# A change to a kernel

A Trainium2 kernel in Tile. Each change is traced through the code before it is run; then its result is given, and at the end why.

## The inputs

From the reference program:

~~~python
D_MODEL = 1024
BATCH = 1
SEQ = 256
DEPTH = 1
N_HEADS = 8
HEAD_DIM = 64
ATTN_WIDTH = N_HEADS * HEAD_DIM
MOBA_BLOCK = 256
MOBA_TOPK = 3
Q_CHUNK = 64
ROPE_THETA = 500000.0
ROT_DIM = HEAD_DIM // 4
CONV_GROUPS = 8
CONV_WIDTH = 512
CONV_K = 3
D_FF = 2816
FFN_CONV_K = 3
GATE_WIDTH = 2 * D_MODEL
IN_WIDTH = 3 * ATTN_WIDTH + 3 * CONV_WIDTH + GATE_WIDTH
DEEPNORM_ALPHA = (2.0 * DEPTH) ** 0.25
DEEPNORM_BETA = (8.0 * DEPTH) ** -0.25
LN_EPS = 1e-5
kernel_name = "hybrid_moba_shortconv_convffn_deepnorm"
_drawn_inputs = setup_inputs
def setup_inputs(seed: int = 0) -> dict:
    key = jax.random.key(seed)
    ks = jax.random.split(key, 16)
    f32 = jnp.float32
    nrm = lambda k, shape, s: jax.random.normal(k, shape, f32) * s
    return {
        "x": jax.random.normal(ks[0], (BATCH, SEQ, D_MODEL), f32),
        "positions": jnp.broadcast_to(jnp.arange(SEQ, dtype=jnp.int32), (BATCH, SEQ)),
        "w_in": nrm(ks[1], (DEPTH, D_MODEL, IN_WIDTH), D_MODEL ** -0.5),
        "b_gate": nrm(ks[2], (DEPTH, GATE_WIDTH), 0.1),
        "w_attn_out": nrm(ks[3], (DEPTH, ATTN_WIDTH, D_MODEL), ATTN_WIDTH ** -0.5),
        "conv_w_mix": nrm(ks[4], (DEPTH, CONV_K, CONV_WIDTH), CONV_K ** -0.5),
        "w_conv_out": nrm(ks[5], (DEPTH, CONV_WIDTH, D_MODEL), CONV_WIDTH ** -0.5),
        "w_o": nrm(ks[6], (DEPTH, D_MODEL, D_MODEL), DEEPNORM_BETA * D_MODEL ** -0.5),
        "ln1_g": 1.0 + nrm(ks[7], (DEPTH, D_MODEL), 0.02),
        "ln1_b": nrm(ks[8], (DEPTH, D_MODEL), 0.02),
        "w_up": nrm(ks[9], (DEPTH, D_MODEL, 2 * D_FF), D_MODEL ** -0.5),
        "conv_w_ffn": nrm(ks[10], (DEPTH, FFN_CONV_K, 2 * D_FF), FFN_CONV_K ** -0.5),
        "w_down": nrm(ks[11], (DEPTH, D_FF, D_MODEL), DEEPNORM_BETA * D_FF ** -0.5),
        "ln2_g": 1.0 + nrm(ks[12], (DEPTH, D_MODEL), 0.02),
        "ln2_b": nrm(ks[13], (DEPTH, D_MODEL), 0.02),
    }
def setup_inputs(seed=0):
    import zlib
    import numpy as np
    out = dict(_drawn_inputs(seed))
    spreads = {}
    factors = {'b_gate': 5.188, 'ln1_g': 2.749, 'ln1_b': 2.867, 'ln2_g': 2.891, 'ln2_b': 2.747}
    for name, (base, spread) in spreads.items():
        noise = np.random.default_rng([zlib.crc32(name.encode()), seed]).standard_normal(out[name].shape)
        drawn = base * np.exp(spread * noise) if base else spread * noise
        out[name] = __import__('jax').numpy.asarray(drawn.astype(out[name].dtype))
    for name, factor in factors.items():
        out[name] = (out[name] * factor).astype(out[name].dtype)
    return out
~~~

## The kernel

This version passes the check below.

~~~python
import math
from contextlib import ExitStack
import concourse.bass as bass
import concourse.tile as tile
from concourse import mybir
from concourse._compat import with_exitstack
F32 = mybir.dt.float32
F32R = mybir.dt.float32r
BF16 = mybir.dt.bfloat16
I32 = mybir.dt.int32
AF = mybir.ActivationFunctionType
ALU = mybir.AluOpType
P = 128
S = 256
D = 1024
KT = D // P
H = 8
HD = 64
AW = 512
CW = 512
DFF = 2816
NP = DFF // P
ALPHA = 2.0 ** 0.25
EPS = 1e-5
SCALE = 1.0 / math.sqrt(HD)
NEG = -1e30
INV_FREQ = [1.0, 0.1939227432012558, 0.03760603070259094, 0.007292664609849453,
            0.0014142135623842478, 0.00027424818836152554, 5.318295734468848e-05,
            1.0313385246263351e-05]
TWO_PI = 6.283185307179586
PI_LO = 3.1415925
MAGIC = 12582912.0
def two_pi_parts(n, bits):
    parts, rest = [], TWO_PI
    for _ in range(n):
        e = math.floor(math.log2(rest))
        q = 2.0 ** (e - bits + 1)
        c = math.floor(rest / q) * q
        parts.append(c)
        rest -= c
    parts.append(rest)
    return parts
CHUNK = 2048
PIECES = {0: (0, 256, 768, 1280, 1792), 1: (0, 768, 1792)}
OFF_B, OFF_C, OFF_H, OFF_G = 3 * AW, 3 * AW + CW, 3 * AW + 2 * CW, 3 * AW + 3 * CW
TAIL = 8
def plan():
    chunks, units, first = [], [], {}
    def chunk(*us):
        c, off = len(chunks), 0
        chunks.append([])
        for k, n, blocks in us:
            chunks[c].append(len(units))
            units.append((c, off, k, n, blocks))
            off += k * n
        assert off <= CHUNK
    def mark(name):
        first[name] = len(units)
    def cols(w, c0):
        chunk(*[(8, P, [(w, 0, 8, c0 + u * P, c0 + (u + 1) * P)]) for u in range(2)])
    def rows(w, k):
        chunk(*[(1, D, [(w, k + u, k + u + 1, 0, D)]) for u in range(2)])
    mark("qkv")
    for k in range(KT):
        chunk((1, S, [("xT", k, k + 1, 0, S)]),
              (2, 512, [("w_in", k, k + 1, 0, 1024)]),
              (1, 512, [("w_in", k, k + 1, 1024, 1536)]))
    for pr in range(2):
        for off in (OFF_H, OFF_C, OFF_B):
            mark((off, pr))
            cols("w_in", off + pr * 256)
    for pr in range(8):
        mark(("g", pr))
        cols("w_in", OFF_G + pr * 256)
    for half in range(2):
        for nm in ("ao", "co"):
            mark((nm, half))
            chunk(*[(4, 256, [(nm, 0, 4, half * 512 + u * 256, half * 512 + u * 256 + 256)]) for u in range(2)])
    mark("wo")
    for k in range(0, 8, 2):
        rows("w_o", k)
    mark("up0")
    for half in range(2):
        chunk(*[(2, 512, [("w_up", k, k + 1, c, c + 256) for k in (4 * half + 2 * u, 4 * half + 2 * u + 1)
                          for c in (0, DFF)]) for u in range(2)])
    for c in range(1, NP // 2):
        mark(("ug", c))
        cols("w_up", c * 256)
        mark(("uv", c))
        cols("w_up", DFF + c * 256)
        d = c - 1
        if 0 <= 2 * d < NP - TAIL:
            mark(("dn", d))
            rows("w_dn", 2 * d)
    for d in range((NP - TAIL) // 2, NP // 2):
        if ("dn", d) not in first:
            mark(("dn", d))
            rows("w_dn", 2 * d)
    return chunks, units, first
def transfers(chunks, units):
    out, at = [], 0
    for c, us in enumerate(chunks):
        end = units[us[-1]][1] + units[us[-1]][2] * units[us[-1]][3]
        cuts = PIECES.get(c, (0, end))
        assert cuts[-1] == end
        out.append([])
        for a, b in zip(cuts, cuts[1:]):
            out[c].append((a, b, at))
            at += P * (b - a)
    return out
@with_exitstack
def layer_kernel(ctx: ExitStack, tc: tile.TileContext, x, wpack, cpack, ln1_g, ln1_b, ln2_g, ln2_b, out):
    nc = tc.nc
    cst = ctx.enter_context(tc.tile_pool(name="cst", bufs=1))
    big = ctx.enter_context(tc.tile_pool(name="big", bufs=1))
    wp = ctx.enter_context(tc.tile_pool(name="wp", bufs=1))
    tmp = ctx.enter_context(tc.tile_pool(name="tmp", bufs=1))
    dram = ctx.enter_context(tc.tile_pool(name="dram", bufs=1, space=bass.MemoryType.DRAM))
    psum = ctx.enter_context(tc.tile_pool(name="psum", bufs=4, space=bass.MemoryType.PSUM))
    single = ExitStack()
    ps_pool = single.enter_context(tc.tile_pool(name="ps", bufs=4, space=bass.MemoryType.PSUM))
    ctx.enter_context(tc.manual_schedule())
    def acc_bank(name):
        return psum.tile([P, 512], F32, tag="acc", name=name)
    def ps_bank(name):
        return ps_pool.tile([P, 512], F32, tag="ps", name=name)
    def scratch(shape, name, bufs=None, tag="scr"):
        return tmp.tile(shape, F32, tag=tag, name=name, bufs=bufs or 6)
    RAW_BUFS, HL_BUFS = 3, 9
    chunks, plan_units, U = plan()
    blocks = transfers(chunks, plan_units)
    units = [dict(chunk=c, off=off, shape=(k, n), h=None, l=None) for c, off, k, n, _ in plan_units]
    raws = []
    XR_CHUNK = 24
    xr = {}
    def issue_dma(c):
        while len(raws) <= c and len(raws) < len(chunks):
            i = len(raws)
            t = wp.tile([P, CHUNK], F32, tag="raw", name=f"raw{i}", bufs=RAW_BUFS)
            raws.append(t)
            for a, b, off in blocks[i]:
                nc.sync.dma_start(t[:, a:b], wpack[off:off + P * (b - a)].rearrange("(p n) -> p n", p=P))
            if i == XR_CHUNK:
                xr["t"] = big.tile([P, 2, D], F32, tag="x", name="xr")
                nc.sync.dma_start(xr["t"], x[0].rearrange("(t p) d -> p t d", p=P))
    def alloc(u, part, tag):
        k, n = units[u]["shape"]
        units[u][part] = wp.tile([P, k, n], F32R, tag=tag, name=f"{tag}{u}", bufs=HL_BUFS)
    def split_start(u):
        issue_dma(units[u]["chunk"] + RAW_BUFS - 1)
        alloc(u, "h", "wh")
        alloc(u, "l", "wl")
    def split_h(u):
        issue_dma(units[u]["chunk"] + RAW_BUFS - 1)
        alloc(u, "h", "wh")
        nc.scalar.activation(units[u]["h"], raw_of(u), AF.Copy)
    def split_l(u):
        alloc(u, "l", "wl")
        nc.vector.tensor_tensor(units[u]["l"], raw_of(u), units[u]["h"].bitcast(F32), op=ALU.subtract)
    def raw_of(u):
        un = units[u]
        k, n = un["shape"]
        return raws[un["chunk"]][:, un["off"]:un["off"] + k * n].rearrange("p (k n) -> p k n", k=k)
    def split_part(u, k0, k1, eng=None):
        un = units[u]
        hl_split(un["h"][:, k0:k1], un["l"][:, k0:k1], raw_of(u)[:, k0:k1], eng)
    def split(u, eng=None):
        if u < len(units) and units[u]["h"] is None:
            split_start(u)
            split_part(u, 0, units[u]["shape"][0], eng)
    def hl_split(h, l, src, eng=None):
        nc.scalar.activation(h, src, AF.Copy)
        (eng or nc.vector).tensor_tensor(l, src, h.bitcast(F32), op=ALU.subtract)
    zeros = cst.tile([P, P], BF16, name="zeros")
    nc.vector.memset(zeros, 0.0)
    ident = cst.tile([P, P], F32, name="ident")
    nc.gpsimd.memset(ident, 0.0)
    nc.gpsimd.affine_select(out=ident, in_=ident, compare_op=ALU.not_equal, fill=1.0, base=0,
                            pattern=[[-1, P]], channel_multiplier=1)
    issue_dma(1)
    warm = ps_bank("warm")
    def warm_up(n):
        for i in range(n):
            nc.tensor.matmul(warm[:, 0:P], zeros, zeros, start=True, stop=True)
    warm_up(34)
    mask = cst.tile([P, 384], F32, name="mask")
    nc.gpsimd.memset(mask, 0.0)
    nc.gpsimd.affine_select(out=mask[:, 256:384], in_=mask[:, 256:384], compare_op=ALU.is_ge, fill=NEG, base=0,
                            pattern=[[-1, P]], channel_multiplier=1)
    nc.gpsimd.affine_select(out=mask[:, 0:128], in_=mask[:, 0:128], compare_op=ALU.is_ge, fill=NEG, base=0,
                            pattern=[[-1, P]], channel_multiplier=1)
    MASK = [mask[:, 0:128], mask[:, 128:384]]
    PCOL = [slice(0, 128), slice(128, 384)]
    neghalf = cst.tile([P, 1], F32, name="neghalf")
    nc.gpsimd.memset(neghalf, -0.5)
    neghalf2 = cst.tile([P, 1], F32, name="neghalf2")
    invf = cst.tile([P, 8], F32, name="invf")
    for i, f in enumerate(INV_FREQ):
        nc.gpsimd.memset(invf[:, i:i + 1], f)
    consts = cst.tile([P, 162], F32, name="consts")
    nc.sync.dma_start(consts, cpack)
    posi = consts[:, 160:162].bitcast(I32)
    xT = big.tile([P, KT, 2, S], F32R, tag="xT", name="xT")
    xh, xl = xT[:, :, 0], xT[:, :, 1]
    def w_ffn(tap, j):
        return consts[:, tap * 44 + j:tap * 44 + j + 1]
    def bias_gate(j):
        return consts[:, 132 + j:133 + j]
    def w_mix(tap, j):
        return consts[:, 148 + tap * 4 + j:149 + tap * 4 + j]
    cs = cst.tile([P, 2, 2, 8], F32, name="cs")
    def rope_tables():
        posf = cst.tile([P, 2], F32, name="posf")
        nc.vector.tensor_copy(posf, posi)
        ang = cst.tile([P, 2, 8], F32, name="ang")
        nc.vector.tensor_tensor(ang, posf[:, :, None].to_broadcast([P, 2, 8]),
                                invf[:, None, :].to_broadcast([P, 2, 8]), op=ALU.mult)
        n = cst.tile([P, 2, 2, 8], F32, name="nrev")
        r = cst.tile([P, 2, 2, 8], F32, name="rrem")
        for f, ph in ((0, 0.25), (1, 0.0)):
            nc.vector.tensor_scalar(n[:, f], ang, 1.0 / TWO_PI, ph, op0=ALU.mult, op1=ALU.add)
        nc.vector.tensor_scalar(n, n, MAGIC, MAGIC, op0=ALU.add, op1=ALU.subtract)
        parts = two_pi_parts(6, 4)
        for f in range(2):
            nc.vector.scalar_tensor_tensor(r[:, f], n[:, f], -parts[0], ang, op0=ALU.mult, op1=ALU.add)
        for c in parts[1:]:
            nc.vector.scalar_tensor_tensor(r, n, -c, r, op0=ALU.mult, op1=ALU.add)
        nc.vector.tensor_scalar(r[:, 0], r[:, 0], math.pi / 2, None, op0=ALU.add)
        nc.vector.tensor_scalar(r, r, PI_LO, -PI_LO, op0=ALU.min, op1=ALU.max)
        nc.scalar.activation(cs, r, AF.Sin)
    def mm3(o, ah, al, bh, bl, start, stop):
        nc.tensor.matmul(o, ah, bh, start=start, stop=False)
        nc.tensor.matmul(o, ah, bl, start=False, stop=False)
        nc.tensor.matmul(o, al, bh, start=False, stop=stop)
    def unit_rows(u, k0, banks, ah, al, first, last, ts=(0, 1)):
        un = units[u]
        nk = un["shape"][0]
        for t in ts:
            for k in range(nk):
                mm3(banks[t], ah[:, k0 + k, t * P:(t + 1) * P], al[:, k0 + k, t * P:(t + 1) * P],
                    un["h"][:, k, :], un["l"][:, k, :], first and k == 0, last and k == nk - 1)
    def unit_cols(u, o, bh, bl, n0=0):
        un = units[u]
        nk = un["shape"][0]
        for k in range(nk):
            wh, wl = un["h"][:, k, n0:n0 + P], un["l"][:, k, n0:n0 + P]
            nc.tensor.matmul(o, wh, bh[:, k, :], start=k == 0, stop=False)
            nc.tensor.matmul(o, wh, bl[:, k, :], start=False, stop=False)
            nc.tensor.matmul(o, wl, bh[:, k, :], start=False, stop=k == nk - 1)
    def unit_cols_wide(u, bank, b):
        un = units[u]
        nk = un["h"].shape[1]
        for k in range(nk):
            nc.tensor.matmul(bank, un["h"][:, k, :], b[:, k].rearrange("p a s -> p (a s)"), start=k == 0, stop=False)
        for k in range(nk):
            nc.tensor.matmul(bank[:, 0:S], un["l"][:, k, :], b[:, k, 0], start=False, stop=k == nk - 1)
    LA = 4
    cur = {"u": 0}
    def ahead(u):
        for v in range(cur["u"], u + LA + 1):
            split(v)
        cur["u"] = max(cur["u"], u + LA + 1)
    qk = big.tile([P, 2, 2, AW], F32, tag="rows", name="qk")
    qkT = big.tile([P, 2, KT, S], F32R, tag="b16", name="qkT")
    vpt = big.tile([P, 3584], F32R, tag="c16", name="vpt")
    vp = vpt[:, 0:2048].rearrange("p (a t n) -> p a t n", a=2, t=2)
    PT = vpt[:, 2048:3584].rearrange("p (a j n) -> p a j n", a=2, j=2)
    yT = big.tile([P, 2, 4, S], F32R, tag="e8", name="yT")
    def rope(t):
        xv = qk[:, t].rearrange("p a (h d) -> p (a h) d", d=HD)[:, :, 0:16].rearrange("p h (i f) -> p h i f", i=2)
        a = scratch([P, 16, 2, 8], f"ra{t}")
        b = scratch([P, 16, 2, 8], f"rb{t}")
        co = cs[:, 0, t][:, None, None, :].to_broadcast([P, 16, 2, 8])
        si = cs[:, 1, t][:, None, None, :].to_broadcast([P, 16, 2, 8])
        nc.vector.tensor_tensor(a, xv, co, op=ALU.mult)
        nc.vector.tensor_tensor(b, xv, si, op=ALU.mult)
        nc.vector.tensor_tensor(xv[:, :, 0, :], a[:, :, 0, :], b[:, :, 1, :], op=ALU.subtract)
        nc.vector.tensor_tensor(xv[:, :, 1, :], a[:, :, 1, :], b[:, :, 0, :], op=ALU.add)
    def turn(squares, src, blocks, home, at):
        n = blocks * 32
        nc.vector.transpose(squares.rearrange("p q (b r) -> p b q r", r=32),
                            src.rearrange("p (b q r) -> p b q r", q=4, r=32))
        for i in range(4):
            nc.gpsimd.dma_start(home[:, :, at + i, 0:n].rearrange("q c n -> c q n"), squares[32 * i:32 * i + 32])
    def turned(dst, home):
        nc.gpsimd.dma_start(dst, home.rearrange("q c i n -> (q c) (i n)"))
    qk_home = dram.tile([4, 32, 8, 256], F32, name="qk_home")
    qk_squares = big.tile([P, 2, 4, 256], F32, tag="d8", name="qk_squares")
    qk_turned = big.tile([P, 2048], F32, tag="x", name="qk_turned")
    p_home = [dram.tile([4, 32, 4, 192], F32, name=f"p_home{p}") for p in range(4)]
    BIG = {}
    def qk_turn(t):
        turn(qk_squares[:, t], qk[:, t].rearrange("p a n -> p (a n)"), 8, qk_home, 4 * t)
        if t == 1:
            turned(qk_turned, qk_home)
    def qk_hl(p):
        b = slice(p, p + 5, 4)
        out = qkT.rearrange("p a b (i r) -> p a b i r", r=32)
        hl_split(out[:, 0, b], out[:, 1, b],
                 qk_turned.rearrange("p (i b r) -> p b i r", b=8, r=32)[:, b])
    SB, SM, PR = {}, {}, {}
    def scores(p):
        SB[p] = [ps_bank(f"s{p}_{j}") for j in range(2)]
        for t in range(2):
            n = (t + 1) * P
            for a, b in ((0, 0), (0, 1), (1, 0)):
                for j in range(2):
                    hs = slice(j * HD, (j + 1) * HD)
                    nc.tensor.matmul(SB[p][j][:, t * 256:t * 256 + n], qkT[hs, a, p, t * P:(t + 1) * P],
                                     qkT[hs, b, 4 + p, 0:n], start=a + b == 0, stop=a == 1)
    def masked(p):
        st = tmp.tile([P, 16], F32, tag="st", name=f"st{p}", bufs=4)
        sm = scratch([P, 2, 384], f"sm{p}", tag="pr", bufs=4)
        for t in range(2):
            for j in range(2):
                nc.vector.tensor_tensor_reduce(
                    out=sm[:, j, PCOL[t]], in0=SB[p][j][:, t * 256:t * 256 + P * (t + 1)], in1=MASK[t], scale=SCALE,
                    scalar=-3.0e38, op0=ALU.add, op1=ALU.max, accum_out=st[:, 2 * t + j:2 * t + j + 1])
        nc.vector.tensor_scalar(st[:, 4:8], st[:, 0:4], -1.0, None, op0=ALU.mult)
        SM[p] = (sm, st)
    def exps(p):
        sm, st = SM[p]
        for t in range(2):
            for j in range(2):
                i = 2 * t + j
                nc.scalar.activation(sm[:, j, PCOL[t]], sm[:, j, PCOL[t]], AF.Exp, bias=st[:, 4 + i:5 + i],
                                     accum_out=st[:, 8 + i:9 + i])
        PR[p] = (sm, st)
    def normalize(p):
        pr, st = PR[p]
        nc.vector.reciprocal(st[:, 12:16], st[:, 8:12])
        for t in range(2):
            for j in range(2):
                i = 2 * t + j
                nc.vector.tensor_scalar(pr[:, j, PCOL[t]], pr[:, j, PCOL[t]], st[:, 12 + i:13 + i], None, op0=ALU.mult)
    def probs_turn(p):
        if "squares" not in BIG:
            BIG["squares"] = big.tile([P, 2, 4, 192], F32, tag="x", name="p_squares")
        pr = PR[p][0].rearrange("p j n -> p (j n)")
        turn(BIG["squares"][:, p % 2], pr, 6, p_home[p], 0)
        turned(pr, p_home[p])
    def probs_hl(p):
        out = PT.rearrange("p a j (b i r) -> p a (j b) i r", i=4, r=32)
        pr = PR[p][0].rearrange("p j n -> p (j n)")
        hl_split(out[:, 0], out[:, 1], pr.rearrange("p (i b r) -> p b i r", i=4, r=32))
    def attend(p):
        b = ps_bank(f"av{p}")
        vs = slice(p * P, (p + 1) * P)
        mm3(b, vp[:, 0, 0, vs], vp[:, 1, 0, vs], PT[:, 0, :, 0:256], PT[:, 1, :, 0:256], True, False)
        late = b.rearrange("p (j q) -> p j q", j=2)[:, :, 128:256]
        mm3(late, vp[:, 0, 1, vs], vp[:, 1, 1, vs], PT[:, 0, :, 256:384], PT[:, 1, :, 256:384], False, True)
        PR[p, "o"] = b
    def attend_hl(p):
        if "aT" not in BIG:
            BIG["aT"] = big.tile([P, 2, 4, S], F32R, tag="d8", name="aT")
        aT = BIG["aT"]
        for j in range(2):
            hs = slice(j * HD, (j + 1) * HD)
            hl_split(aT[hs, 0, p, :], aT[hs, 1, p, :], PR[p, "o"][hs, j * 256:(j + 1) * 256])
    after = {}
    def at(u, f, *a):
        after.setdefault(u, []).append((f, a))
    def run(u):
        for f, a in after.pop(u, []):
            f(*a)
    def evac_rows(i, banks):
        for t in range(2):
            nc.scalar.activation(qk[:, t, i, :], banks[t], AF.Copy)
    def evac_v(banks):
        for t in range(2):
            hl_split(vp[:, 0, t], vp[:, 1, t], banks[t])
    C0 = U[(OFF_H, 0)]
    for t in range(2):
        at(C0, rope, t)
        at(C0, qk_turn, t)
    for p in range(4):
        at(C0 + 3 + p // 2, qk_hl, p)
    for p in range(4):
        s = C0 + 4 + 3 * p
        at(s, scores, p)
        at(s + 1, masked, p)
        at(s + 2, exps, p)
        at(s + 3, normalize, p)
        at(s + 3, probs_turn, p)
        s = C0 + 9 + 4 * p
        at(s + 1, probs_hl, p)
        at(s + 3, attend, p)
        at(s + 4, attend_hl, p)
    def x_split(k):
        issue_dma(k + RAW_BUFS - 1)
        hl_split(xh[:, k, :], xl[:, k, :], raws[k][:, 0:S])
    def qkv_split(k):
        if k < KT:
            x_split(k)
            u = U["qkv"] + 3 * k + 1
            if k < 3:
                split_start(u)
                split_part(u, 0, 1)
                split_part(u, 1, 2)
            split(u)
            split(u + 1)
    def qkv_weights(k, m):
        ua, ub = (units[U["qkv"] + 3 * k + 1 + e] for e in range(2))
        return (ub["h"][:, 0, :], ub["l"][:, 0, :]) if m == 2 else (ua["h"][:, m, :], ua["l"][:, m, :])
    banks = [[acc_bank(f"{m}{t}") for t in range(2)] for m in "qk"] + [[ps_bank(f"v{t}") for t in range(2)]]
    def qkv_passes(k, m, ts, ps):
        wh, wl = qkv_weights(k, m)
        for t in ts:
            for p in ps:
                nc.tensor.matmul(banks[m][t], (xl if p == 2 else xh)[:, k, t * P:(t + 1) * P], wl if p == 1 else wh,
                                 start=k == 0 and p == 0, stop=k == KT - 1 and p == 2)
    split_start(1)
    issue_dma(RAW_BUFS - 1)
    nc.vector.tensor_copy(xh[:, 0, :], raws[0][:, 0:S])
    nc.vector.tensor_tensor(xl[:, 0, :], raws[0][:, 0:S], xh[:, 0, :].bitcast(F32), op=ALU.subtract)
    w0, wh0, wl0 = raw_of(1), units[1]["h"], units[1]["l"]
    nc.vector.tensor_copy(wh0[:, 0], w0[:, 0])
    qkv_passes(0, 0, (0, 1), (0, 2))
    nc.vector.tensor_tensor(wl0[:, 0], w0[:, 0], wh0[:, 0].bitcast(F32), op=ALU.subtract)
    qkv_passes(0, 0, (0, 1), (1,))
    split_part(1, 1, 2)
    qkv_passes(0, 1, (0, 1), (0, 2, 1))
    split(2)
    qkv_passes(0, 2, (0, 1), (0, 2, 1))
    qkv_split(1)
    qkv_split(2)
    for k in range(1, KT):
        for m in range(3):
            if k >= KT - 2 and m < 2:
                split(C0 + 2 * (k - KT + 2) + m)
            qkv_passes(k, m, (0, 1), (0, 1, 2))
            if k == KT - 1:
                if m < 2:
                    evac_rows(m, banks[m])
                else:
                    evac_v(banks[m])
        qkv_split(k + 2)
        if k == 2:
            rope_tables()
    cur["u"] = C0 + 4
    CB = {}
    def conv1(pr):
        h = scratch([P, 2, S], f"ch{pr}")
        nc.scalar.activation(h, CB["h", pr], AF.Copy)
        z = scratch([P, 2, S + 2], f"z{pr}", tag="z", bufs=1)
        nc.vector.memset(z[:, :, 0:2], 0.0)
        nc.vector.tensor_tensor(z[:, :, 2:S + 2], CB["c", pr], h, op=ALU.mult)
        CB["z", pr] = z
    def conv2(pr):
        z = CB["z", pr]
        t = scratch([P, 2, S], f"ct{pr}")
        for e in range(2):
            nc.scalar.activation(t[:, e], z[:, e, 2:S + 2], AF.Copy, scale=w_mix(2, 2 * pr + e))
        for e in range(2):
            for tap in (1, 0):
                nc.vector.scalar_tensor_tensor(t[:, e], z[:, e, tap:S + tap], w_mix(tap, 2 * pr + e), t[:, e],
                                               op0=ALU.mult, op1=ALU.add)
        CB["t", pr] = t
    def conv3(pr):
        t = CB["t", pr]
        nc.vector.tensor_tensor(t, CB["b", pr], t, op=ALU.mult)
        hl_split(yT[:, 0, 2 * pr:2 * pr + 2, :], yT[:, 1, 2 * pr:2 * pr + 2, :], t)
    for pr in range(2):
        at(U[(OFF_B, pr)], conv1, pr)
        at(U[(OFF_B, pr)] + 1, conv2, pr)
        at(U[(OFF_B, pr)] + 2, conv3, pr)
        for nm, off in (("h", OFF_H), ("c", OFF_C), ("b", OFF_B)):
            bank = acc_bank(f"{nm}{pr}")
            CB[nm, pr] = bank.rearrange("p (e t) -> p e t", e=2)
            for e in range(2):
                u = U[(off, pr)] + e
                ahead(u)
                unit_cols(u, bank[:, e * 256:(e + 1) * 256], xh, xl)
                run(u)
    GB = {}
    gates = None
    def gate(j):
        nc.scalar.activation(gates[:, j % 8, j // 8, :], GB.pop(("s", j)), AF.Sigmoid, bias=bias_gate(j))
    def gate_sum(j):
        bank = GB.pop(j)
        g = scratch([P, S], f"gs{j}")
        nc.scalar.activation(g, bank[:, S:2 * S], AF.Copy)
        nc.vector.tensor_tensor(g, bank[:, 0:S], g, op=ALU.add)
        GB["s", j] = g
    for j in range(16):
        at(U[("g", 0)] + max(j, 1), gate_sum, j)
        at(U[("g", 0)] + max(j + 1, 2), gate, j)
    for j in range(16):
        u = U[("g", 0)] + j
        ahead(u)
        GB[j] = acc_bank(f"g{j}")
        unit_cols_wide(u, GB[j], xT)
        if gates is None:
            gates = big.tile([P, 8, 2, S], F32, tag="b16", name="gates")
        run(u)
    run(U[("g", 0)] + 16)
    assert not after, list(after)
    ln1 = big.tile([P, 2, D], F32, tag="d8", name="ln1")
    for i, g in enumerate((ln1_g, ln1_b)):
        nc.gpsimd.dma_start(ln1[:, i, :], bass.AP(tensor=g.tensor, offset=g.offset, ap=[[0, P], [1, D]]))
    mT = big.tile([P, 2, KT, S], F32R, tag="c16", name="mT")
    M = {}
    def mix(i, bank):
        t = scratch([P, 2, S], f"m{i}")
        nc.vector.tensor_tensor(t, gates[:, i], bank.rearrange("p (a t) -> p a t", a=2), op=ALU.mult)
        nc.vector.tensor_tensor(t[:, 0], t[:, 0], t[:, 1], op=ALU.add)
        M[i] = t[:, 0]
    def mix_hl(i):
        hl_split(mT[:, 0, i, :], mT[:, 1, i, :], M.pop(i))
    for half in range(2):
        for e in range(2):
            ua, uc = U[("ao", half)] + e, U[("co", half)] + e
            for n in range(2):
                i = half * 4 + e * 2 + n
                if i > 1:
                    mix_hl(i - 2)
                ahead(uc + n - 1)
                bank = ps_bank(f"y{i}")
                unit_cols(uc, bank[:, 256:512], yT[:, 0], yT[:, 1], n * P)
                unit_cols(ua, bank[:, 0:256], BIG["aT"][:, 0], BIG["aT"][:, 1], n * P)
                mix(i, bank)
    def norm_stats(r, stats, pieces):
        mv = tmp.tile([P, 4], F32, tag="mv", name="mv", bufs=4)
        nc.vector.bn_aggr(mv[:, 0:2], stats[:, 0:pieces, :])
        nc.vector.tensor_scalar(mv[:, 2:3], mv[:, 1:2], EPS, None, op0=ALU.add)
        nc.gpsimd.tensor_tensor(mv[:, 3:4], mv[:, 2:3], neghalf, op=ALU.pow)
        return mv
    def norm_apply(o, r, mv, g, b):
        nc.vector.scalar_tensor_tensor(o, r, mv[:, 0:1], g, op0=ALU.subtract, op1=ALU.mult)
        nc.vector.scalar_tensor_tensor(o, o, mv[:, 3:4], b, op0=ALU.mult, op1=ALU.add)
    def norm_second(r, mv, ln, cs):
        nc.vector.scalar_tensor_tensor(r[:, cs], r[:, cs], mv[:, 3:4], ln[:, 1, cs], op0=ALU.mult, op1=ALU.add)
    def norm_first(r, mv, ln, cs):
        nc.vector.scalar_tensor_tensor(r[:, cs], r[:, cs], mv[:, 0:1], ln[:, 0, cs], op0=ALU.subtract, op1=ALU.mult)
    x1 = big.tile([P, 2, D], F32, tag="rows", name="x1")
    x1T = big.tile([P, KT, 2, S], F32R, tag="xT", name="x1T")
    def residual(t, nh, bank, res, r, stats, piece, c0, c1):
        nc.vector.scalar_tensor_tensor(r[:, c0:c1], res[:, t, c0:c1], ALPHA, bank[:, c0 - nh * 512:c1 - nh * 512],
                                       op0=ALU.mult, op1=ALU.add)
        nc.vector.bn_stats(stats[:, piece, :], r[:, c0:c1])
    def norm1(t, r, stats):
        mv = norm_stats(r, stats, 2)
        for c in range(2):
            cc = slice(c * 512, (c + 1) * 512)
            norm_apply(x1[:, t, cc], r[:, cc], mv, ln1[:, 0, cc], ln1[:, 1, cc])
    def wo_rows(k, t, banks, nhs=(0, 1)):
        un = units[U["wo"] + k]
        for nh in nhs:
            mm3(banks[nh], mT[:, 0, k, t * P:(t + 1) * P], mT[:, 1, k, t * P:(t + 1) * P],
                un["h"][:, 0, nh * 512:(nh + 1) * 512], un["l"][:, 0, nh * 512:(nh + 1) * 512], k == 0, k == 7)
    xr = xr["t"]
    r1 = [xr[:, t] for t in range(2)]
    st1 = [tmp.tile([P, 4, 6], F32, tag="stats", name=f"stats{t}", bufs=2) for t in range(2)]
    banks = [acc_bank(f"o0{nh}") for nh in range(2)]
    for k in range(8):
        for v in range(cur["u"], min(U["wo"] + k + LA + 1, U["up0"] + 1)):
            split(v)
            cur["u"] = v + 1
        wo_rows(k, 0, banks)
        if k < 2:
            mix_hl(6 + k)
    for nh in range(2):
        residual(0, nh, banks[nh], xr, r1[0], st1[0], nh, nh * 512, nh * 512 + 512)
    norm1(0, r1[0], st1[0])
    nc.scalar.activation(neghalf2, neghalf, AF.Silu)
    banks = [acc_bank(f"o1{nh}") for nh in range(2)]
    for k in range(4):
        wo_rows(k, 1, banks)
        if k < 3:
            split(U["up0"] + 1 + k)
    for k in range(4, 8):
        wo_rows(k, 1, banks, (0,))
    def x1_transpose(t, cs=(0, 1)):
        for c in cs:
            b = ps_bank(f"x1t{t}{c}")
            for j in range(4):
                nc.tensor.transpose(b[:, j * P:(j + 1) * P], x1[:, t, (4 * c + j) * P:(4 * c + j + 1) * P], ident)
            hl_split(x1T[:, 4 * c:4 * c + 4, 0, t * P:(t + 1) * P], x1T[:, 4 * c:4 * c + 4, 1, t * P:(t + 1) * P],
                     b.rearrange("p (j t) -> p j t", j=4))
    ln2 = big.tile([P, 2, D], F32, tag="e8", name="ln2")
    for i, g in enumerate((ln2_g, ln2_b)):
        nc.gpsimd.dma_start(ln2[:, i, :], bass.AP(tensor=g.tensor, offset=g.offset, ap=[[0, P], [1, D]]))
    FT = {}
    PB = {}
    def f_tile(i):
        g = i // 8
        if g not in FT:
            FT[g] = big.tile([P, 8, 2, S], F32R, tag=("b16", "c16", "b16")[g], name=f"f{g}")
        return FT[g][:, i % 8]
    def ffn0_act(i):
        PB["b", i] = scratch([P, 2, S], f"fb{i}")
        nc.scalar.activation(PB["b", i], PB[i][:, :, S:2 * S], AF.Copy)
    def ffn0_dve(i):
        both = PB.pop(("b", i))
        nc.vector.tensor_tensor(both, PB[i][:, :, 0:S], both, op=ALU.add)
        PB[i] = both.rearrange("p a t -> p (a t)")
    def ffn1_act(i):
        PB["c", i] = [scratch([P, S], f"fc{i}_{a}", tag="pr", bufs=4) for a in range(2)]
        for a, j in ((0, i), (1, NP + i)):
            nc.scalar.activation(PB["c", i][a], PB[i][:, a * S:(a + 1) * S], AF.Copy, scale=w_ffn(2, j))
    def ffn1_dve(i):
        pb = PB[i]
        for a, j in ((0, i), (1, NP + i)):
            c = PB["c", i][a]
            nc.vector.scalar_tensor_tensor(c[:, 1:S], pb[:, a * S:a * S + S - 1], w_ffn(1, j), c[:, 1:S],
                                           op0=ALU.mult, op1=ALU.add)
            nc.vector.scalar_tensor_tensor(c[:, 2:S], pb[:, a * S:a * S + S - 2], w_ffn(0, j), c[:, 2:S],
                                           op0=ALU.mult, op1=ALU.add)
    def ffn2_act(i):
        PB["s", i] = scratch([P, S], f"fs{i}")
        nc.scalar.activation(PB["s", i], PB["c", i][0], AF.Silu)
    def ffn2_dve(i):
        PB["f", i] = scratch([P, S], f"ff{i}")
        nc.vector.tensor_tensor(PB["f", i], PB.pop(("s", i)), PB.pop(("c", i))[1], op=ALU.mult)
    def ffn3_act(i):
        nc.scalar.activation(f_tile(i)[:, 0, :], PB["f", i], AF.Copy)
    def ffn3_dve(i):
        ft = f_tile(i)
        nc.vector.tensor_tensor(ft[:, 1, :], PB.pop(("f", i)), ft[:, 0, :].bitcast(F32), op=ALU.subtract)
    FFN = ((ffn0_act, ffn0_dve), (ffn1_act, ffn1_dve), (ffn2_act, ffn2_dve), (ffn3_act, ffn3_dve))
    residual(1, 0, banks[0], xr, r1[1], st1[1], 0, 0, 512)
    x1_transpose(0)
    for k in range(4, 8):
        wo_rows(k, 1, banks, (1,))
    residual(1, 1, banks[1], xr, r1[1], st1[1], 1, 512, 1024)
    norm1(1, r1[1], st1[1])
    cur["u"] = U["up0"] + 4
    u0 = U["up0"]
    rows = {}
    def up0_rows(t):
        bank = acc_bank("up0_1") if t else ps_bank("up0_0")
        for c in range(4):
            if t == 0 and c == 3:
                x1_transpose(1, (0,))
            unit_rows(u0 + c, 2 * c, {t: bank}, x1T[:, :, 0], x1T[:, :, 1], c == 0, c == 3, ts=(t,))
        rr = scratch([P, 512], f"up0r_{t}")
        rows[t] = rr
        return bank, rr
    b0, r0 = up0_rows(0)
    x1_transpose(1, (1,))
    nc.scalar.activation(r0, b0, AF.Copy)
    for v in range(4, 8):
        split(u0 + v)
    cur["u"] = u0 + 8
    b1, r1 = up0_rows(1)
    nc.scalar.activation(r1, b1, AF.Copy)
    for i in range(2):
        PB[i] = acc_bank(f"pb{i}")
    single.close()
    pairs = ctx.enter_context(tc.tile_pool(name="pairs", bufs=2, space=bass.MemoryType.PSUM))
    def ps_pair(name):
        return pairs.tile([P, 2, 512], F32, tag="pair", name=name)
    def up0_T(i):
        for a in range(2):
            for t in range(2):
                nc.tensor.transpose(PB[i][:, a * S + t * P:a * S + (t + 1) * P],
                                    rows[t][:, a * 256 + i * P:a * 256 + (i + 1) * P], ident)
    dacc = [[acc_bank(f"d{t}{nh}") for nh in range(2)] for t in range(2)]
    def down(i, ts=(0, 1), nhs=(0, 1)):
        un = units[U[("dn", i // 2)] + i % 2]
        ft = f_tile(i)
        for t in ts:
            for nh in nhs:
                mm3(dacc[t][nh], ft[:, 0, t * P:(t + 1) * P], ft[:, 1, t * P:(t + 1) * P],
                    un["h"][:, 0, nh * 512:(nh + 1) * 512], un["l"][:, 0, nh * 512:(nh + 1) * 512],
                    i == 0, i == NP - 1 or (t == 1 and nh == 1 and i == NP - TAIL - 1))
    def down_part(i, bank, c):
        un = units[U[("dn", i // 2)] + i % 2]
        ft = f_tile(i)
        mm3(bank[:, 0:256], ft[:, 0, P:2 * P], ft[:, 1, P:2 * P],
            un["h"][:, 0, c * 256:(c + 1) * 256], un["l"][:, 0, c * 256:(c + 1) * 256], i == NP - TAIL, i == NP - 1)
    pending = []
    def take(n):
        out = []
        for stage, i in list(pending):
            if len(out) < n and i not in [p for _, p in out]:
                out.append((stage, i))
                pending.remove((stage, i))
        return out
    seq = []
    for c in range(1, NP // 2):
        for e in range(2):
            i = 2 * c + e
            seq.append(("g", i, U[("ug", c)] + e))
            seq.append(("v", i, U[("uv", c)] + e))
            d = i - 3
            if 0 <= d < NP - TAIL:
                seq.append(("d", d, U[("dn", d // 2)] + d % 2))
    for d in range(NP - TAIL, NP):
        seq.append(("t", d, U[("dn", d // 2)] + d % 2))
    done = {"h": cur["u"] - seq[0][2], "l": cur["u"] - seq[0][2]}
    def slot(k, stages):
        for st, i in stages:
            FFN[st][0](i)
        la = LA if k < 20 else LA + 1
        while done["h"] < min(len(seq), k + la + 2):
            split_h(seq[done["h"]][2])
            done["h"] += 1
        while done["l"] < min(len(seq), k + la + 1):
            split_l(seq[done["l"]][2])
            done["l"] += 1
        for st, i in stages:
            FFN[st][1](i)
    tail_from = next(k for k, s in enumerate(seq) if s[0] == "t")
    for k, (kind, i, u) in enumerate(seq[:tail_from]):
        if kind == "g":
            pair = ps_pair(f"pb{i}")
            unit_cols_wide(u, pair[:, 0], x1T)
        elif kind == "v":
            unit_cols_wide(u, pair[:, 1], x1T)
            PB[i] = pair
        else:
            down(i)
        if k == 0:
            up0_T(0)
            up0_T(1)
            pending.extend([(st, p) for p in range(2) for st in (1, 2, 3)])
        stages = take(2 if k > 11 or len(pending) > 6 else 1)
        if kind == "v":
            stages.insert(0, (0, i))
            pending.extend([(st, i) for st in (1, 2, 3)])
        slot(k, stages)
    def finish(t):
        r = x1[:, t]
        stats = tmp.tile([P, 4, 6], F32, tag="stats", name=f"rstats{t}", bufs=2)
        if t == 0:
            for k in range(TAIL):
                down(NP - TAIL + k, (t,))
                slot(tail_from + k, take(2))
            assert not pending
            for nh in range(2):
                residual(t, nh, dacc[t][nh], x1, r, stats, nh, nh * 512, nh * 512 + 512)
        else:
            for i in range(NP - TAIL, NP):
                down(i, (t,), (0,))
            nc.vector.scalar_tensor_tensor(r[:, 512:1024], x1[:, t, 512:1024], ALPHA, dacc[t][1], op0=ALU.mult, op1=ALU.add)
            for c in range(2):
                residual(t, 0, dacc[t][0], x1, r, stats, c, c * 256, c * 256 + 256)
            for c in range(2, 4):
                bank = ps_pair(f"e{c}")[:, 0]
                for i in range(NP - TAIL, NP):
                    down_part(i, bank, c)
                nc.vector.tensor_tensor(r[:, c * 256:c * 256 + 256], r[:, c * 256:c * 256 + 256], bank[:, 0:256], op=ALU.add)
                nc.vector.bn_stats(stats[:, c, :], r[:, c * 256:c * 256 + 256])
        mv = norm_stats(r, stats, 2 if t == 0 else 4)
        if t == 0:
            for c in range(2):
                cc = slice(c * 512, (c + 1) * 512)
                norm_apply(r[:, cc], r[:, cc], mv, ln2[:, 0, cc], ln2[:, 1, cc])
                nc.sync.dma_start(out[0, t * P:(t + 1) * P, cc], r[:, cc])
            return
        for c in range(2):
            norm_first(r, mv, ln2, slice(c * 512, c * 512 + 512))
        for cc, queue in ((slice(0, 640), nc.sync), (slice(640, D), nc.scalar)):
            norm_second(r, mv, ln2, cc)
            queue.dma_start(out[0, t * P:(t + 1) * P, cc], r[:, cc])
    for t in range(2):
        finish(t)
_INS = ['x', 'ln1_g', 'ln1_b', 'ln2_g', 'ln2_b']
def packed(inputs):
    import numpy as np
    f = {k: np.asarray(v) for k, v in inputs.items()}
    mats = dict(xT=f["x"][0].T, w_in=f["w_in"][0], ao=f["w_attn_out"][0], co=f["w_conv_out"][0], w_o=f["w_o"][0],
                w_up=f["w_up"][0], w_dn=f["w_down"][0])
    chunks, units, _ = plan()
    rows = np.zeros((len(chunks), P, CHUNK), np.float32)
    for c, off, k, n, blocks in units:
        for w, k0, k1, c0, c1 in blocks:
            m = (k1 - k0) * (c1 - c0)
            rows[c, :, off:off + m] = mats[w][k0 * P:k1 * P, c0:c1].reshape(k1 - k0, P, c1 - c0).transpose(1, 0, 2).reshape(P, m)
            off += m
    wpack = np.concatenate([rows[c, :, a:b].ravel() for c, cuts in enumerate(transfers(chunks, units)) for a, b, _ in cuts])
    cpack = np.concatenate([f["conv_w_ffn"][0].reshape(3, 2 * NP, P).transpose(2, 0, 1).reshape(P, 6 * NP),
                            f["b_gate"][0].reshape(16, P).T,
                            f["conv_w_mix"][0].reshape(3, 4, P).transpose(2, 0, 1).reshape(P, 12),
                            f["positions"][0].astype(np.int32).reshape(2, P).T.copy().view(np.float32)], axis=1)
    return dict(wpack=wpack, cpack=np.ascontiguousarray(cpack))
def kernel(**inputs):
    import numpy as np
    import concourse.bacc as bacc
    from concourse.bass_utils import run_bass_kernel_spmd
    nc = bacc.Bacc("TRN2", target_bir_lowering=False, num_devices=1)
    arrays, aps = {}, {}
    for name, a in {**{n: np.ascontiguousarray(inputs[n]) for n in _INS}, **packed(inputs)}.items():
        arrays[f"in_{name}"] = a
        aps[name] = nc.dram_tensor(f"in_{name}", a.shape, mybir.dt.from_np(a.dtype), kind="ExternalInput").ap()
    o = nc.dram_tensor("out_0", (1, S, D), F32, kind="ExternalOutput").ap()
    with tile.TileContext(nc) as tc:
        layer_kernel(tc, *(aps[n] for n in ("x", "wpack", "cpack", "ln1_g", "ln1_b", "ln2_g", "ln2_b")), o)
    r = run_bass_kernel_spmd(nc, [arrays], core_ids=[0])
    return r.results[0]["out_0"]
~~~

## The check

Each version is built for the chip and then run in the instruction-level simulator with its race detector on. The run must end, and the outputs must be finite and agree with the reference within bounds. A version can fail by a data race, a semaphore race, a deadlock, NaN or inf, wrong values, a read of memory that it has not written, or a refusal by the build. The simulator fills memory that was never written with NaN and refuses most reads of bytes that still belong to an earlier tile. Tile gives a tile its slot at its first write; tiles of one tag take their slots in the order in which the code first writes them, while other ready work may be reordered; a deadlock over slots is found when the kernel is built. The race detector takes semaphore waits and drains, with what follows from them, as order. Queue order serves between TensorE's matmuls and transposes, except in the row-tile case below; on another engine it does not order a compute instruction's write after an earlier compute instruction's read, whatever the distance. It also counts as data races, when nothing orders them, two engines on one PSUM bank and 32-partition quadrant, reads included; two matmuls from different row tiles of one tiling mode into one bank and quadrant; and two Pool instructions in which different Q7 cores both read or both write the same 16 partitions, the cores being counted from each operand's start partition. A wait on an engine's compute instruction covers its earlier compute instructions. Most reads of SBUF or PSUM bytes last written under another tensor's name are refused, padding included.

## Change 1, to the kernel above

~~~diff
--- before.py
+++ after.py
@@ -374,18 +374,16 @@
         at(C0, rope, t)
         at(C0, qk_turn, t)
     for p in range(4):
-        at(C0 + 3 + p // 2, qk_hl, p)
-    for p in range(4):
-        s = C0 + 4 + 3 * p
+        at(C0 + 6 + p, qk_hl, p)
+    for p, s in enumerate((C0 + 8, C0 + 10, C0 + 11, C0 + 12)):
         at(s, scores, p)
         at(s + 1, masked, p)
         at(s + 2, exps, p)
         at(s + 3, normalize, p)
         at(s + 3, probs_turn, p)
-        s = C0 + 9 + 4 * p
-        at(s + 1, probs_hl, p)
-        at(s + 3, attend, p)
-        at(s + 4, attend_hl, p)
+        at(C0 + 16 + 3 * p, probs_hl, p)
+        at(C0 + 18 + 3 * p, attend, p)
+        at(C0 + 19 + 3 * p, attend_hl, p)
     def x_split(k):
         issue_dma(k + RAW_BUFS - 1)
         hl_split(xh[:, k, :], xl[:, k, :], raws[k][:, 0:S])
@@ -473,8 +471,10 @@
                 unit_cols(u, bank[:, e * 256:(e + 1) * 256], xh, xl)
                 run(u)
     GB = {}
-    gates = None
     def gate(j):
+        if "gates" not in BIG:
+            BIG["gates"] = big.tile([P, 8, 2, S], F32, tag="b16", name="gates")
+        gates = BIG["gates"]
         nc.scalar.activation(gates[:, j % 8, j // 8, :], GB.pop(("s", j)), AF.Sigmoid, bias=bias_gate(j))
     def gate_sum(j):
         bank = GB.pop(j)
@@ -490,8 +490,6 @@
         ahead(u)
         GB[j] = acc_bank(f"g{j}")
         unit_cols_wide(u, GB[j], xT)
-        if gates is None:
-            gates = big.tile([P, 8, 2, S], F32, tag="b16", name="gates")
         run(u)
     run(U[("g", 0)] + 16)
     assert not after, list(after)
@@ -502,7 +500,7 @@
     M = {}
     def mix(i, bank):
         t = scratch([P, 2, S], f"m{i}")
-        nc.vector.tensor_tensor(t, gates[:, i], bank.rearrange("p (a t) -> p a t", a=2), op=ALU.mult)
+        nc.vector.tensor_tensor(t, BIG["gates"][:, i], bank.rearrange("p (a t) -> p a t", a=2), op=ALU.mult)
         nc.vector.tensor_tensor(t[:, 0], t[:, 0], t[:, 1], op=ALU.add)
         M[i] = t[:, 0]
     def mix_hl(i):
~~~

### Trace

1. Hunks in order.
 (a) `qk_hl` moves from `C0 + 3 + p // 2` to `C0 + 6 + p`. It touches `qk_turned` (tag "x") and `qkT` (tag "b16").
 (b) `scores`, `masked`, `exps`, `normalize` and `probs_turn` take a base `s` from the tuple `C0+8, +10, +11, +12`. They touch the "ps" banks, "st", "pr", `p_squares` (tag "x") and `p_home`.
 (c) `probs_hl`, `attend` and `attend_hl` move to `C0 + 16/18/19 + 3p`. They touch `PT` (in "c16"), a "ps" bank and `aT` (tag "d8").
 (d) `gates` is created inside `gate` on first use and kept in `BIG["gates"]` (tag "b16"). The creation in the loop goes.
 (e) `mix` reads `BIG["gates"]`.

2. Unit numbers. The qkv part has 8 chunks of 3 units, 0 to 23, so `C0` = 24. The conv units are h0 24-25, c0 26-27, b0 28-29, h1 30-31, c1 32-33, b1 34-35. Gates run 36 to 51, and `run(U[("g", 0)] + 16)` is `run(52)`. The new times are:
 - `qk_hl`: 30, 31, 32, 33
 - `scores`: 32, 34, 35, 36
 - `masked`: 33, 35, 36, 37
 - `exps`: 34, 36, 37, 38
 - `normalize` and `probs_turn`: 35, 37, 38, 39
 - `probs_hl`: 40, 43, 46, 49
 - `attend`: 42, 45, 48, 51
 - `attend_hl`: 43, 46, 49, 52

 Does any key miss a `run`? The largest is 52 and it is run, so `assert not after` holds.

3. Does each stage follow its producer in code? `scores(0)` at 32 reads `qkT` blocks 0 and 4, which `slice(p, p + 5, 4)` of `qk_hl(0)` wrote at 30. `scores(1)` at 34 follows 31, `scores(2)` at 35 follows 32, and `scores(3)` at 36 follows 33. Each of `masked`, `exps` and `normalize` is one unit later than the stage before it. `probs_hl(p)` at 40, 43, 46, 49 comes after `probs_turn(p)` at 35, 37, 38, 39. The dictionary entries `SB`, `SM`, `PR` are therefore set before use.

4. PSUM "ps" has four slots. First writes come in the order warm, v0, v1, s0_0, s0_1, s1_0, s1_1, s2_0, s2_1, s3_0, s3_1, av0 and on. The s0 pair can take the fourth slot and warm's; the s1 pair takes those of v0 and v1, freed by `evac_v`. `scores(2)` at 35 needs the s0 pair, which `masked(0)` released at 33. `scores(3)` at 36 needs the s1 pair, released by `masked(1)` at 35. Could a release come after its claimant in one `run`? `run(35)` holds normalize(0), probs_turn(0), masked(1), scores(2); `run(36)` holds exps(1), masked(2), scores(3). Entries for lower p come first, so each release precedes its claimant. `masked(0)` reads the banks that `scores(0)` wrote, and both come ahead of `scores(2)` in code, so a cycle here is unlikely. av0 at 42 comes after `masked(3)` at 37, when every s bank is read out.

5. Row tiles. `scores` uses partitions 0-63 for j=0 and 64-127 for j=1, on two different banks. If a bank passes from an s tile of one j to one of the other, `masked` on VectorE reads it in between, and the new matmul waits on that read's release. Two row tiles therefore do not meet in one bank unordered. Warm's matmuls use all 128 rows, which is another tiling mode.

6. Tag "x", one slot: `qk_turned`, `p_squares`, `xr`. The last read of `qk_turned` is `qk_hl(3)` at 33; the first write of `p_squares` is `probs_turn(0)` at 35. Is there a deadlock with `xr`, whose load sits on the same queue as the weights? Chunks 8-13 are conv, 14-21 gates, 22 and 23 the first ao and co, so chunk 24 is issued by the split of unit 52 (chunk 22 + 2). `ahead(48)` does that split. The last use of `p_squares` is `probs_turn(3)` at 39, nine units earlier, so `xr` waits only on transfers already issued. This closes.

7. The halves `BIG["squares"][:, p % 2]` are rewritten by p=2 at 38 after p=0 at 35, and by p=3 at 39 after p=1 at 37. The transpose waits on the transfers that read that half. Those wait on their own transpose, and `turned` waits on its own `p_home[p]`; neither needs a later VectorE instruction. The Trainium skill's DMA page says two DMAs through one engine are unordered and only the completion semaphore orders them; Tile derives that wait from the tracked `p_home` tile. The shorter distance costs only a stall.

8. Tag "b16": `qkT`, then `gates`. The first write of `gates` is `gate(0)` at 36 + 2 = 38, and `qkT` is last read by `scores(3)` at 36. ScalarE waits on TensorE there, and `scores(3)` waits on nothing that `gate` produces: `masked(1)` precedes it. Its next user is `f0`, first written by the ffn stages long after `mix`. Does `gate` see its name? It assigns a local `gates` from `BIG["gates"]`, and `BIG` is defined before the attention functions. `gate` fills all 16 blocks, j=0 at 38 to j=15 at 52: index `j % 8`, `j // 8` covers [8, 2]. `mix` reads it after `run(52)`. No other line uses the old name.

9. `PT` has one copy, rewritten for each p. `attend(0)` 42 then `probs_hl(1)` 43; 45 then 46; 48 then 49; `attend(3)` 51. Each read precedes the next write in code, so Tile makes the writer wait on the matmuls. `probs_hl` fills both `a` halves over the full 2 × 384 columns, and `attend` reads columns 0:256 and 256:384 of what was written. `mT` takes "c16" with `mix_hl(0)`, after 51.

10. Tag "d8": `qk_squares`, `aT`, `ln1`. `aT` is first written at 43, long after `qk_turn`. `attend_hl(3)` at 52 falls in the last `run`, before the `ln1` transfers and before `unit_cols(ua, ...)` reads `aT`. The `ln1` transfers wait on the Pool queue for `aT` to be released. Does the ao/co section need Pool? Its splits and mixes are on ScalarE and VectorE, so the release comes.

11. Tag "pr" has four slots and four `sm` tiles; the `fc` tiles come in the ffn. "st" has four for four. In "scr" the conv and gate tiles keep their own order: conv1/2/3 at 28-30 and 34-36, `gate_sum` from 37. No attention stage after `rope` takes one. Sizes are unchanged, so there is no space question.

12. Bank conflicts in `attend_hl`: ScalarE and VectorE read one bank. For a given j the VectorE line needs `h`, so it follows ScalarE. j=0 and j=1 use partitions 0-63 and 64-127, that is, other quadrants; the Trainium skill's PSUM page keys collisions by bank and quadrant. The next user of the bank waits on both.

13. Weighing. The change moves attention stages to other units with every producer still ahead of its consumer, and makes `gates` lazily. The riskiest access is the write of `gates` over `qkT` at unit 38, closed by `scores(3)` at 36. Next is `scores(3)` into the s1 banks, closed by `masked(1)` at 35. No fault was found; what remains is a scheduling effect of denser transfers, which the tracked waits should cover. The forecast is a pass.

Verdict before the run: it passes the check (chance of passing: 90 in 100).

### Result

The version passed the check. It also gave the right result on a Trainium2 chip.

## Why change 1 passed

A near version deadlocked:

~~~text
DeadlockException: Deadlock detected!
Tile p_squares_907 (needed by I-908, InstStreamTranspose from kernel.py::281) is waiting for a slot of tag 'x' of pool 'big' (bufs=1); all of that tag's slots are held by qk_turned_157.
Tile raw19_1022 (needed by I-1023, InstDMACopy from kernel.py::142) is waiting for a slot of tag 'raw' of pool 'wp' (bufs=3); all of that tag's slots are held by raw16_739, raw17_821, raw18_930.
If the tiles on a line above must be live at the same time, raise bufs= for their tag or give some of them another tag.
  line 786, in kernel: with tile.TileContext(nc) as tc:
~~~

From that version to this one:

~~~diff
--- before.py
+++ after.py
@@ -375,6 +375,6 @@
         at(C0, qk_turn, t)
     for p in range(4):
-        s = C0 + 8 + 2 * p
-        at(s - 1, qk_hl, p)
+        at(C0 + 6 + p, qk_hl, p)
+    for p, s in enumerate((C0 + 8, C0 + 10, C0 + 11, C0 + 12)):
         at(s, scores, p)
         at(s + 1, masked, p)
@@ -382,7 +382,7 @@
         at(s + 3, normalize, p)
         at(s + 3, probs_turn, p)
-        at(s + 9, probs_hl, p)
-        at(s + 11, attend, p)
-        at(s + 12, attend_hl, p)
+        at(C0 + 16 + 3 * p, probs_hl, p)
+        at(C0 + 18 + 3 * p, attend, p)
+        at(C0 + 19 + 3 * p, attend_hl, p)
     def x_split(k):
         issue_dma(k + RAW_BUFS - 1)
@@ -472,6 +472,8 @@
                 run(u)
     GB = {}
-    gates = None
     def gate(j):
+        if "gates" not in BIG:
+            BIG["gates"] = big.tile([P, 8, 2, S], F32, tag="b16", name="gates")
+        gates = BIG["gates"]
         nc.scalar.activation(gates[:, j % 8, j // 8, :], GB.pop(("s", j)), AF.Sigmoid, bias=bias_gate(j))
     def gate_sum(j):
@@ -489,6 +491,4 @@
         GB[j] = acc_bank(f"g{j}")
         unit_cols_wide(u, GB[j], xT)
-        if gates is None:
-            gates = big.tile([P, 8, 2, S], F32, tag="b16", name="gates")
         run(u)
     run(U[("g", 0)] + 16)
@@ -501,5 +501,5 @@
     def mix(i, bank):
         t = scratch([P, 2, S], f"m{i}")
-        nc.vector.tensor_tensor(t, gates[:, i], bank.rearrange("p (a t) -> p a t", a=2), op=ALU.mult)
+        nc.vector.tensor_tensor(t, BIG["gates"][:, i], bank.rearrange("p (a t) -> p a t", a=2), op=ALU.mult)
         nc.vector.tensor_tensor(t[:, 0], t[:, 0], t[:, 1], op=ALU.add)
         M[i] = t[:, 0]
~~~

The easiest place to break was the single slot of tag "x" (`bufs=1`). `qk_turned` must receive its last read before `probs_turn` first writes `p_squares`.

In this version, `at(C0 + 6 + p, qk_hl, p)` gives units 30, 31, 32 and 33. `probs_turn(0)` runs at 32 + 3 = 35, so all four reads come first in code.

The near version has `s = C0 + 8 + 2 * p` and `at(s - 1, qk_hl, p)`, which gives 31, 33, 35 and 37. `probs_turn(0)` is again at 35. In that `run` it precedes `qk_hl(2)`, because `after` keeps registration order and p=0 is registered first. `qk_hl(3)` is two units later still.

The message fits: `p_squares_907`, needed by InstStreamTranspose I-908, waits for the slot held by `qk_turned_157`. The transpose is on `nc.vector`, and the remaining reads include VectorE subtracts behind it. The message does not name those reads; `qk_hl(2)` and `qk_hl(3)` are likely.

The `raw19_1022` line is likely a consequence, since the splits that free raw16 to raw18 also end on VectorE, behind the transpose.

The rule, from the check's text and the message, is that a tile takes its slot at its first write and waits while all of that tag's slots are held, here by the old tile until its last reader is done. By the same rule, moving the `gates` creation is likely inert.

The trace in hindsight. Step 6 decided it, with "The last read of `qk_turned` is `qk_hl(3)` at 33; the first write of `p_squares` is `probs_turn(0)` at 35"; both numbers recount. Step 13 ranked the `gates` write over `qkT` as the riskiest access, while the near run shows that tag "x" was the tight one; its `gates` claim still holds, 36 before 38. The pass settles the doubt about slot cycles in tags "x", "b16" and "ps" for this schedule. The separate chip run gave the right result. Step 7 rested on Tile deriving the `p_home` wait, which no printed line shows.

To carry over. When stages are moved along a schedule, list for each one-slot tag the unit of the old tile's last reader and of the new tile's first write. Where both fall in one unit, use the order in which they were registered.
